# Tile padding, product step grouping, side-work pacing and a split-precision retention value product

A Trainium2 kernel in Tile, reviewed for correctness before it was run.

## The reference

~~~python
import jax
import jax.numpy as jnp
from jax import lax
import numpy as np
D_MODEL = 2048
BATCH = 1
SEQ = 256
DEPTH = 2
HEAD_DIM = 128
ROPE_THETA = 500000.0
ROPE_DIM = HEAD_DIM // 4
N_MEM = 256
X_HEADS = 4
MOBA_HEADS = 8
MOBA_BLOCK = 256
MOBA_TOPK = 3
MOBA_QCHUNK = 32
NSA_HEADS = 8
NSA_GROUPS = 2
NSA_CMP_LEN = 32
NSA_CMP_STRIDE = 16
NSA_SEL_LEN = 64
NSA_TOPK = 16
NSA_WINDOW = 512
NSA_QCHUNK = 64
WIN_QBLOCK = 128
RET_HEADS = 8
RET_DK = 256
RET_DV = 512
RET_CHUNK = 128
RET_THETA = 10000.0
D_FF = 5632
CONV_WIDTH = 3
N_EVEN = (DEPTH + 1) // 2
N_ODD = DEPTH // 2
RMS_EPS = 1e-6
NEG = -1e30
FORCE = 1e9
AB_SIZES = (MOBA_HEADS * HEAD_DIM,) * 3 + (NSA_HEADS * HEAD_DIM,) + (NSA_GROUPS * HEAD_DIM,) * 6 + (NSA_HEADS * 3,)
AB_COLS = sum(AB_SIZES)
C_SIZES = (RET_HEADS * RET_DK,) * 2 + (RET_HEADS * RET_DV,) * 2
C_COLS = sum(C_SIZES)
kernel_name = 'hybrid_moba_nsa_retention_convffn'
def _split(t, sizes):
    out, start = [], 0
    for s in sizes:
        out.append(t[..., start:start + s])
        start += s
    return out
def _rmsnorm(x, g):
    xf = x.astype(jnp.float32)
    y = xf * lax.rsqrt(jnp.mean(jnp.square(xf), axis=-1, keepdims=True) + RMS_EPS)
    return (y * g.astype(jnp.float32)).astype(x.dtype)
def _heads(t, n):
    B, S, _ = t.shape
    return t.reshape(B, S, n, -1).transpose(0, 2, 1, 3)
def _merge(t):
    B, H, S, d = t.shape
    return t.transpose(0, 2, 1, 3).reshape(B, S, H * d)
def _rope(x, positions, rot_dim, theta):
    half = rot_dim // 2
    inv = jnp.float32(theta) ** (-jnp.arange(half, dtype=jnp.float32) / half)
    ang = positions.astype(jnp.float32)[:, None, :, None] * inv
    cos, sin = jnp.cos(ang), jnp.sin(ang)
    xr = x[..., :rot_dim].astype(jnp.float32)
    x1, x2 = xr[..., :half], xr[..., half:]
    rot = jnp.concatenate([x1 * cos - x2 * sin, x1 * sin + x2 * cos], axis=-1).astype(x.dtype)
    if rot_dim == x.shape[-1]:
        return rot
    return jnp.concatenate([rot, x[..., rot_dim:]], axis=-1)
def _moba(q, k, v):
    B, H, S, d = q.shape
    nb = -(-S // MOBA_BLOCK)
    sp = nb * MOBA_BLOCK
    pad = ((0, 0), (0, 0), (0, sp - S), (0, 0))
    q, k, v = jnp.pad(q, pad), jnp.pad(k, pad), jnp.pad(v, pad)
    kb = k.reshape(B, H, nb, MOBA_BLOCK, d)
    vb = v.reshape(B, H, nb, MOBA_BLOCK, d)
    kmean = jnp.mean(kb.astype(jnp.float32), axis=3)
    gate = jnp.einsum('bhsd,bhnd->bhsn', q.astype(jnp.float32), kmean)
    q_blk = jnp.arange(sp) // MOBA_BLOCK
    past = jnp.arange(nb)[None, :] < q_blk[:, None]
    gate = jnp.where(past, gate, NEG)
    kk = min(MOBA_TOPK, nb)
    g_val, g_idx = lax.top_k(gate, kk)
    g_ok = g_val > NEG / 2
    scale = d ** -0.5
    b_i = jnp.arange(B)[:, None, None, None]
    h_i = jnp.arange(H)[None, :, None, None]
    QC = MOBA_QCHUNK
    def chunk(c):
        s0 = c * QC
        qc = lax.dynamic_slice_in_dim(q, s0, QC, axis=2)
        idx = lax.dynamic_slice_in_dim(g_idx, s0, QC, axis=2)
        ok = lax.dynamic_slice_in_dim(g_ok, s0, QC, axis=2)
        k_sel = kb[b_i, h_i, idx]
        v_sel = vb[b_i, h_i, idx]
        own = s0 // MOBA_BLOCK
        k_own = lax.dynamic_index_in_dim(kb, own, axis=2, keepdims=False)
        v_own = lax.dynamic_index_in_dim(vb, own, axis=2, keepdims=False)
        s_sel = jnp.einsum('bhqd,bhqnkd->bhqnk', qc, k_sel).astype(jnp.float32) * scale
        s_sel = jnp.where(ok[..., None], s_sel, NEG).reshape(B, H, QC, kk * MOBA_BLOCK)
        s_own = jnp.einsum('bhqd,bhkd->bhqk', qc, k_own).astype(jnp.float32) * scale
        q_pos = s0 + jnp.arange(QC)
        k_pos = own * MOBA_BLOCK + jnp.arange(MOBA_BLOCK)
        s_own = jnp.where(k_pos[None, :] <= q_pos[:, None], s_own, NEG)
        p = jax.nn.softmax(jnp.concatenate([s_sel, s_own], axis=-1), axis=-1).astype(v.dtype)
        p_sel = p[..., :kk * MOBA_BLOCK].reshape(B, H, QC, kk, MOBA_BLOCK)
        p_own = p[..., kk * MOBA_BLOCK:]
        return (jnp.einsum('bhqnk,bhqnkd->bhqd', p_sel, v_sel)
                + jnp.einsum('bhqk,bhkd->bhqd', p_own, v_own))
    out = lax.map(chunk, jnp.arange(sp // QC))
    out = out.transpose(1, 2, 0, 3, 4).reshape(B, H, sp, d)
    return out[:, :, :S]
def _compress(t, pe, w1, w2):
    B, G, S, d = t.shape
    f = NSA_CMP_LEN // NSA_CMP_STRIDE
    n_sub = S // NSA_CMP_STRIDE
    n_cmp = n_sub - f + 1
    sub = t.reshape(B, G, n_sub, NSA_CMP_STRIDE, d)
    blocks = jnp.concatenate([sub[:, :, i:i + n_cmp] for i in range(f)], axis=3) + pe
    h = jax.nn.silu(blocks.reshape(B, G, n_cmp, NSA_CMP_LEN * d) @ w1)
    return h @ w2
def _nsa(q, k_c, v_c, k_s, v_s, k_w, v_w, gate_logits, positions, pe_k, w1_k, w2_k, pe_v, w1_v, w2_v):
    B, H, S, d = q.shape
    G = NSA_GROUPS
    R = H // G
    f32 = jnp.float32
    scale = d ** -0.5
    pos = jnp.arange(S)
    kc = _compress(k_c, pe_k, w1_k, w2_k)
    vc = _compress(v_c, pe_v, w1_v, w2_v)
    n_cmp = kc.shape[2]
    qg = q.reshape(B, G, R, S, d)
    s_c = jnp.einsum('bgrsd,bgnd->bgrsn', qg, kc).astype(f32) * scale
    c_ok = (jnp.arange(n_cmp) * NSA_CMP_STRIDE + NSA_CMP_LEN - 1)[None, :] <= pos[:, None]
    p_c = jnp.where(c_ok, jax.nn.softmax(jnp.where(c_ok, s_c, NEG), axis=-1), 0.0)
    o_c = jnp.einsum('bgrsn,bgnd->bgrsd', p_c.astype(vc.dtype), vc)
    n_sel = S // NSA_SEL_LEN
    c_start = np.arange(n_cmp) * NSA_CMP_STRIDE
    s_start = np.arange(n_sel) * NSA_SEL_LEN
    cover = (c_start[:, None] < s_start[None, :] + NSA_SEL_LEN) & (c_start[:, None] + NSA_CMP_LEN > s_start[None, :])
    imp = jnp.einsum('bgrsn,nj->bgsj', p_c, jnp.asarray(cover, f32))
    blk = pos // NSA_SEL_LEN
    j = jnp.arange(n_sel)
    forced = (j[None, :] == 0) | (j[None, :] == blk[:, None]) | (j[None, :] == blk[:, None] - 1)
    imp = jnp.where(forced, FORCE, jnp.where(j[None, :] <= blk[:, None], imp, NEG))
    kk = min(NSA_TOPK, n_sel)
    s_val, s_idx = lax.top_k(imp, kk)
    s_ok = s_val > NEG / 2
    q_rot = _rope(q, positions, ROPE_DIM, ROPE_THETA).reshape(B, G, R, S, d)
    k_s = _rope(k_s, positions, ROPE_DIM, ROPE_THETA)
    k_w = _rope(k_w, positions, ROPE_DIM, ROPE_THETA)
    ksb = k_s.reshape(B, G, n_sel, NSA_SEL_LEN, d)
    vsb = v_s.reshape(B, G, n_sel, NSA_SEL_LEN, d)
    b_i = jnp.arange(B)[:, None, None, None]
    g_i = jnp.arange(G)[None, :, None, None]
    QC = NSA_QCHUNK
    def chunk(c):
        s0 = c * QC
        qc = lax.dynamic_slice_in_dim(q_rot, s0, QC, axis=3)
        idx = lax.dynamic_slice_in_dim(s_idx, s0, QC, axis=2)
        ok = lax.dynamic_slice_in_dim(s_ok, s0, QC, axis=2)
        k_sel = ksb[b_i, g_i, idx]
        v_sel = vsb[b_i, g_i, idx]
        sc = jnp.einsum('bgrqd,bgqnkd->bgrqnk', qc, k_sel).astype(f32) * scale
        k_pos = idx[..., None] * NSA_SEL_LEN + jnp.arange(NSA_SEL_LEN)
        q_pos = s0 + jnp.arange(QC)
        valid = ok[..., None] & (k_pos <= q_pos[:, None, None])
        sc = jnp.where(valid[:, :, None], sc, NEG).reshape(B, G, R, QC, kk * NSA_SEL_LEN)
        p = jax.nn.softmax(sc, axis=-1).astype(v_sel.dtype).reshape(B, G, R, QC, kk, NSA_SEL_LEN)
        return jnp.einsum('bgrqnk,bgqnkd->bgrqd', p, v_sel)
    o_s = lax.map(chunk, jnp.arange(S // QC))
    o_s = o_s.transpose(1, 2, 3, 0, 4, 5).reshape(B, G, R, S, d)
    nqb = S // WIN_QBLOCK
    span = NSA_WINDOW + WIN_QBLOCK
    kv_idx = jnp.arange(nqb)[:, None] * WIN_QBLOCK + jnp.arange(span)[None, :]
    padw = ((0, 0), (0, 0), (NSA_WINDOW, 0), (0, 0))
    k_win = jnp.pad(k_w, padw)[:, :, kv_idx]
    v_win = jnp.pad(v_w, padw)[:, :, kv_idx]
    qb = q_rot.reshape(B, G, R, nqb, WIN_QBLOCK, d)
    sw = jnp.einsum('bgrcqd,bgckd->bgrcqk', qb, k_win).astype(f32) * scale
    q_pos = pos.reshape(nqb, WIN_QBLOCK)
    k_pos = kv_idx - NSA_WINDOW
    dist = q_pos[:, :, None] - k_pos[:, None, :]
    w_ok = (dist >= 0) & (dist < NSA_WINDOW) & (k_pos[:, None, :] >= 0)
    p_w = jax.nn.softmax(jnp.where(w_ok, sw, NEG), axis=-1).astype(v_win.dtype)
    o_w = jnp.einsum('bgrcqk,bgckd->bgrcqd', p_w, v_win).reshape(B, G, R, S, d)
    gates = jax.nn.sigmoid(gate_logits.astype(f32)).reshape(B, S, H, 3).transpose(0, 2, 1, 3).reshape(B, G, R, S, 3)
    o = gates[..., 0:1] * o_c + gates[..., 1:2] * o_s + gates[..., 2:3] * o_w
    return o.reshape(B, H, S, d).astype(q.dtype)
def _mixer_ab(h, positions, w_in, pe_k, w1_k, w2_k, pe_v, w1_v, w2_v, w_out):
    mq, mk, mv, nq, nkc, nvc, nks, nvs, nkw, nvw, ng = _split(h @ w_in, AB_SIZES)
    mq = _rope(_heads(mq, MOBA_HEADS), positions, ROPE_DIM, ROPE_THETA)
    mk = _rope(_heads(mk, MOBA_HEADS), positions, ROPE_DIM, ROPE_THETA)
    o_a = _moba(mq, mk, _heads(mv, MOBA_HEADS))
    o_b = _nsa(_heads(nq, NSA_HEADS), _heads(nkc, NSA_GROUPS), _heads(nvc, NSA_GROUPS),
               _heads(nks, NSA_GROUPS), _heads(nvs, NSA_GROUPS), _heads(nkw, NSA_GROUPS),
               _heads(nvw, NSA_GROUPS), ng, positions, pe_k, w1_k, w2_k, pe_v, w1_v, w2_v)
    o = jnp.concatenate([o_a, o_b.astype(o_a.dtype)], axis=1)
    return _merge(o) @ w_out
def _retention(q, k, v):
    B, H, S, dk = q.shape
    dv = v.shape[-1]
    C = RET_CHUNK
    nch = S // C
    log_g = jnp.log(1.0 - jnp.exp2(-5.0 - jnp.arange(H, dtype=jnp.float32)))
    n = jnp.arange(C, dtype=jnp.float32)
    diff = n[:, None] - n[None, :]
    decay = jnp.where(diff >= 0, jnp.exp(jnp.maximum(diff, 0.0) * log_g[:, None, None]), 0.0)
    q_dec = jnp.exp((n + 1.0) * log_g[:, None])[:, :, None]
    k_dec = jnp.exp((C - 1.0 - n) * log_g[:, None])[:, :, None]
    c_dec = jnp.exp(C * log_g)[:, None, None]
    def to_chunks(t):
        return t.reshape(B, H, nch, C, t.shape[-1]).transpose(2, 0, 1, 3, 4)
    def step(state, xs):
        qi, ki, vi = xs
        intra = jnp.einsum('bhnm,bhmv->bhnv', jnp.einsum('bhnd,bhmd->bhnm', qi, ki) * decay, vi)
        cross = jnp.einsum('bhnd,bhdv->bhnv', qi, state) * q_dec
        state = state * c_dec + jnp.einsum('bhmd,bhmv->bhdv', ki * k_dec, vi)
        return state, intra + cross
    state0 = jnp.zeros((B, H, dk, dv), jnp.float32)
    _, out = lax.scan(step, state0, (to_chunks(q), to_chunks(k), to_chunks(v)))
    return out.transpose(1, 2, 0, 3, 4).reshape(B, H, S, dv)
def _mixer_c(h, positions, w_in, gn_gain, w_out):
    f32 = jnp.float32
    q, k, v, g = _split(h @ w_in, C_SIZES)
    q = _rope(_heads(q, RET_HEADS), positions, RET_DK, RET_THETA).astype(f32)
    k = _rope(_heads(k, RET_HEADS), positions, RET_DK, RET_THETA).astype(f32) * RET_DK ** -0.5
    v = _heads(v, RET_HEADS).astype(f32)
    y = _retention(q, k, v)
    mu = jnp.mean(y, axis=-1, keepdims=True)
    var = jnp.mean(jnp.square(y - mu), axis=-1, keepdims=True)
    y = (y - mu) * lax.rsqrt(var + RMS_EPS) * gn_gain.astype(f32)[None, :, None, :]
    y = _merge(y).astype(h.dtype)
    return (jax.nn.silu(g) * y) @ w_out
def _cross_attn(h, mem_n, w_q, w_kv, w_o):
    q = _heads(h @ w_q, X_HEADS)
    k, v = _split(mem_n @ w_kv, (X_HEADS * HEAD_DIM, X_HEADS * HEAD_DIM))
    k, v = _heads(k, X_HEADS), _heads(v, X_HEADS)
    s = jnp.einsum('bhsd,bhmd->bhsm', q, k).astype(jnp.float32) * HEAD_DIM ** -0.5
    p = jax.nn.softmax(s, axis=-1).astype(v.dtype)
    return _merge(jnp.einsum('bhsm,bhmd->bhsd', p, v)) @ w_o
def _conv_ffn(h, w_up, conv_w, conv_b, w_down):
    S = h.shape[1]
    u = h @ w_up
    up = jnp.pad(u, ((0, 0), (CONV_WIDTH - 1, 0), (0, 0)))
    c = conv_b + sum(conv_w[i] * up[:, i:i + S] for i in range(CONV_WIDTH))
    gate, val = _split(c, (D_FF, D_FF))
    return (jax.nn.silu(gate) * val) @ w_down
def setup_inputs(seed: int = 0) -> dict:
    key = jax.random.key(seed)
    ks = jax.random.split(key, 26)
    f32 = jnp.float32
    def nrm(k, shape, scale):
        return jax.random.normal(k, shape, f32) * scale
    def gain(k, shape):
        return 1.0 + nrm(k, shape, 0.02)
    D = D_MODEL
    positions = (jax.random.randint(ks[2], (BATCH, 1), 0, 1024, dtype=jnp.int32)
                 + jnp.arange(SEQ, dtype=jnp.int32)[None, :])
    return {
        'x': nrm(ks[0], (BATCH, SEQ, D), 1.0),
        'mem': nrm(ks[1], (BATCH, N_MEM, D), 1.0),
        'positions': positions,
        'norm_mix': gain(ks[3], (DEPTH, D)),
        'norm_cross': gain(ks[4], (DEPTH, D)),
        'norm_ffn': gain(ks[5], (DEPTH, D)),
        'norm_mem': gain(ks[6], (D,)),
        'norm_final': gain(ks[7], (D,)),
        'w_in_ab': nrm(ks[8], (N_EVEN, D, AB_COLS), D ** -0.5),
        'cmp_pe_k': nrm(ks[9], (N_EVEN, NSA_CMP_LEN, HEAD_DIM), 0.1),
        'cmp_w1_k': nrm(ks[10], (N_EVEN, NSA_CMP_LEN * HEAD_DIM, HEAD_DIM), (NSA_CMP_LEN * HEAD_DIM) ** -0.5),
        'cmp_w2_k': nrm(ks[11], (N_EVEN, HEAD_DIM, HEAD_DIM), HEAD_DIM ** -0.5),
        'cmp_pe_v': nrm(ks[12], (N_EVEN, NSA_CMP_LEN, HEAD_DIM), 0.1),
        'cmp_w1_v': nrm(ks[13], (N_EVEN, NSA_CMP_LEN * HEAD_DIM, HEAD_DIM), (NSA_CMP_LEN * HEAD_DIM) ** -0.5),
        'cmp_w2_v': nrm(ks[14], (N_EVEN, HEAD_DIM, HEAD_DIM), HEAD_DIM ** -0.5),
        'w_out_ab': nrm(ks[15], (N_EVEN, D, D), D ** -0.5),
        'w_in_c': nrm(ks[16], (N_ODD, D, C_COLS), D ** -0.5),
        'ret_gn': gain(ks[17], (N_ODD, RET_HEADS, RET_DV)),
        'w_out_c': nrm(ks[18], (N_ODD, RET_HEADS * RET_DV, D), (RET_HEADS * RET_DV) ** -0.5),
        'w_q_x': nrm(ks[19], (DEPTH, D, X_HEADS * HEAD_DIM), D ** -0.5),
        'w_kv_x': nrm(ks[20], (DEPTH, D, 2 * X_HEADS * HEAD_DIM), D ** -0.5),
        'w_o_x': nrm(ks[21], (DEPTH, X_HEADS * HEAD_DIM, D), (X_HEADS * HEAD_DIM) ** -0.5),
        'w_up': nrm(ks[22], (DEPTH, D, 2 * D_FF), D ** -0.5),
        'conv_w': nrm(ks[23], (DEPTH, CONV_WIDTH, 2 * D_FF), CONV_WIDTH ** -0.5),
        'conv_b': nrm(ks[24], (DEPTH, 2 * D_FF), 0.02),
        'w_down': nrm(ks[25], (DEPTH, D_FF, D), D_FF ** -0.5),
    }
def reference(x, mem, positions, norm_mix, norm_cross, norm_ffn, norm_mem, norm_final,
              w_in_ab, cmp_pe_k, cmp_w1_k, cmp_w2_k, cmp_pe_v, cmp_w1_v, cmp_w2_v, w_out_ab,
              w_in_c, ret_gn, w_out_c, w_q_x, w_kv_x, w_o_x, w_up, conv_w, conv_b, w_down):
    mem_n = _rmsnorm(mem, norm_mem)
    h = x
    for l in range(DEPTH):
        hn = _rmsnorm(h, norm_mix[l])
        if l % 2 == 0:
            e = l // 2
            h = h + _mixer_ab(hn, positions, w_in_ab[e], cmp_pe_k[e], cmp_w1_k[e], cmp_w2_k[e],
                              cmp_pe_v[e], cmp_w1_v[e], cmp_w2_v[e], w_out_ab[e])
        else:
            o = l // 2
            h = h + _mixer_c(hn, positions, w_in_c[o], ret_gn[o], w_out_c[o])
        h = h + _cross_attn(_rmsnorm(h, norm_cross[l]), mem_n, w_q_x[l], w_kv_x[l], w_o_x[l])
        h = h + _conv_ffn(_rmsnorm(h, norm_ffn[l]), w_up[l], conv_w[l], conv_b[l], w_down[l])
    return _rmsnorm(h, norm_final)
_drawn_inputs = setup_inputs
def setup_inputs(seed=0):
    import zlib
    import numpy as np
    out = dict(_drawn_inputs(seed))
    spreads = {}
    factors = {'norm_cross': 8.0,
     'norm_mem': 8.0,
     'norm_final': 8.013,
     'cmp_pe_k': 8.0,
     'ret_gn': 5.89,
     'norm_ffn': 3.492,
     'conv_b': 3.925}
    for name, (base, spread) in spreads.items():
        noise = np.random.default_rng([zlib.crc32(name.encode()), seed]).standard_normal(out[name].shape)
        drawn = base * np.exp(spread * noise) if base else spread * noise
        out[name] = jnp.asarray(drawn.astype(out[name].dtype))
    for name, factor in factors.items():
        out[name] = (out[name] * factor).astype(out[name].dtype)
    return out
~~~

## The kernel before

This version passed the check below.

Parts that the change does not touch are left out, as marked.

~~~python
from contextlib import ExitStack
from collections import deque
from itertools import chain
import numpy as np
import concourse.bass as bass
import concourse.tile as tile
from concourse import mybir
from concourse._compat import with_exitstack
from concourse.masks import make_identity
F32 = mybir.dt.float32
F32R = mybir.dt.float32r
BF16 = mybir.dt.bfloat16
I32 = mybir.dt.int32
AF = mybir.ActivationFunctionType
ALU = mybir.AluOpType
AX = mybir.AxisListType
P = 128
S = 256
D = 2048
ND = D // P
EPS = 1e-6
NEG = -1e30
D_FF = 5632
NFF = D_FF // P
RET_HEADS = 8
FFN_CHUNKS = ((6, 6, 8, 8, 8, 8), (8, 8, 8, 8, 8, 4))
MAGIC = 12582912.0
PAR, PAR_END = {}, 0
for _name, _n in (("mix", 32), ("cross", 32), ("mem", 16), ("ffn", 32), ("gn", 32), ("pe_k", 32),
                  ("pe_v", 32), ("conv0", 352), ("conv1", 352)):
    PAR[_name] = (PAR_END, PAR_END + _n)
    PAR_END += _n
def cols(c0, c1, n):
    return [(c, n) for c in range(c0, c1, n)]
WIDTHS = {
    "w_in_ab": cols(0, 2048, 256) + cols(2048, 3072, 512) + cols(3072, 5376, 256) + [(5376, 280)],
    "w_in_c": cols(0, 4096, 256) + cols(4096, 12288, 512),
    "w_up": cols(0, 2 * D_FF, 256),
    "w_q_x": cols(0, 512, 256),
    "w_kv_x": cols(0, 512, 256) + [(512, 512)],
    "w_out_ab": cols(0, D, 512),
    "w_out_c": cols(0, D, 512),
    "w_o_x": cols(0, D, 512),
    "w_down": cols(0, D, 512),
}
PI_IN = 3.1415925
def pieces(value, n, bits, top):
    out, rest, q = [], float(value), float(top)
    for _ in range(n):
        p = np.floor(rest / q) * q
        out.append(float(p))
        rest -= p
        q /= 2.0**bits
    out.append(float(np.float32(rest)))
    return out
@with_exitstack
def hybrid_kernel(ctx: ExitStack, tc: tile.TileContext, a, out):
    nc = tc.nc
    pe, act, dve, pool = nc.tensor, nc.scalar, nc.vector, nc.gpsimd
    sb = ctx.enter_context(tc.tile_pool(name="sb", bufs=1))
    ps = ctx.enter_context(tc.tile_pool(name="ps", bufs=1, space=bass.MemoryType.PSUM))
    count = [0]
    def new(shape, dt=F32, tag=None, bufs=1):
        count[0] += 1
        name = f"t{count[0]}"
        return sb.tile(shape, dt, name=name, tag=tag or name, bufs=bufs)
    def work(shape=(P, S), tag="w", bufs=12):
        return new(list(shape), F32, tag, bufs)
    def long():
        return new([P, 512], F32, "long", 9)
    def small(n):
        return new([P, n], F32, "small", 12)
    def acc_tile():
        count[0] += 2
        return [ps.tile([P, 512], F32, name=f"acc{count[0] + i}", tag="acc", bufs=4) for i in range(2)]
    def bank():
        count[0] += 1
        return ps.tile([P, 512], F32, name=f"bank{count[0]}", tag="bank", bufs=4)
    def slab_tile():
        return new([P, 2 * S], F32R, "xs", 32)
    ones = new([P, P])
    pool.memset(ones, 1.0)
    ident = new([P, P])
    make_identity(nc, ident)
    eps = new([P, 1])
    pool.memset(eps, EPS)
    ident_bf = new([P, P], BF16)
    stack = new([P, 32])
    def raw_tile():
        return new([P, 1024], F32, "raw", 4)
    par = new([P, PAR_END])
    def load_par(eng, *names):
        c0, c1 = PAR[names[0]][0], PAR[names[-1]][1]
        eng.dma_start(par[:, c0:c1], a["par"][:, c0:c1])
    def gain(name):
        return par[:, PAR[name][0] : PAR[name][1]]
# ... lines 97 to 99 left out
    class Norm:
        def __init__(self):
            self.sq = new([P, 8], F32, "sq", 2)
        def add(self, t, g):
            junk = new([P, 512], F32, "p", 7)
            act.activation(junk, part(t, g), AF.Square, accum_out=self.sq[:, 4 * t + g : 4 * t + g + 1])
        def column(self, c=None):
            v = small(2)
            dve.tensor_reduce(v, self.sq.rearrange("p (t i) -> p t i", t=2), axis=AX.X, op=ALU.add)
            self.c = rsqrt_of(v, D, c)
            return self.c
        def row_steps(self):
# ... lines 112 to 114 left out
            yield
            act.activation(self.r, on_rows(self.c), AF.Copy)
    def rsqrt_col(sums, n):
        b = bank()
        for t in range(2):
            pe.matmul(b[:, t : t + 1], sums[:, t * P : (t + 1) * P], ones[:, 0:1], start=True, stop=True)
        return rsqrt_of(b[:, 0:2], n)
    def rsqrt_of(sums, n, r=None):
        v = small(2)
        dve.tensor_scalar(v, sums, 1.0 / n, EPS, op0=ALU.mult, op1=ALU.add)
        i = new([P, 2], I32, "smalli", 4)
        dve.tensor_scalar(i, v.bitcast(I32), 1, None, op0=ALU.logical_shift_right)
        r = r.bitcast(I32) if r is not None else new([P, 2], I32, "rcol", 4)
        dve.tensor_scalar(r, i, -1.0, 1597463007.0, op0=ALU.mult, op1=ALU.add)
        r = r.bitcast(F32)
        dve.tensor_scalar_mul(v, v, -0.5)
        for _ in range(3):
            q = small(2)
            dve.tensor_mul(q, r, r)
            dve.tensor_mul(q, q, v)
            dve.scalar_tensor_tensor(r, q, 1.5, r, op0=ALU.add, op1=ALU.mult)
        return r
    def on_rows(col):
        b = bank()
        for t in range(2):
            pe.matmul(b[:, t * P : (t + 1) * P], col[:, t : t + 1].to_broadcast([P, P]), ident, start=True, stop=True)
        return b[:, 0:S]
    def xhat_hi(x, h, gcol):
        act.activation(x[:, 0:S], h, AF.Copy, scale=gcol)
    def xhat_lo(x, h, gcol):
        dve.scalar_tensor_tensor(x[:, S:], h, gcol, x[:, 0:S].bitcast(F32), op0=ALU.mult, op1=ALU.subtract)
    def xhat(h, gcol):
        x = slab_tile()
# ... lines 148 to 150 left out
    def split(src):
        x = slab_tile()
        act.activation(x[:, 0:S], src, AF.Copy)
        dve.tensor_sub(x[:, S:], src, x[:, 0:S].bitcast(F32))
        return x
    class Weight:
        def __init__(self, name, k, layer=0):
            self.flat, self.k = a[name][layer], k
        def part(self, s, m, c0, ncol):
            o = self.k * c0 + s * P * ncol
            return self.flat[o : o + P * m * ncol].rearrange("(p f) -> p f", p=P)
    def weights(w, s0, ns, c0, ncol):
        per = 1024 // ncol
        for r0 in range(0, ns, per):
            m = min(per, ns - r0)
            raw, hi, lo = raw_tile(), new([P, 1024], F32R, "whi", 4), new([P, 1024], F32R, "wlo", 4)
            nc.sync.dma_start(raw[:, 0 : m * ncol], w.part(s0 + r0, m, c0, ncol))
            act.activation(hi[:, 0 : m * ncol], raw[:, 0 : m * ncol], AF.Copy)
            dve.tensor_sub(lo[:, 0 : m * ncol], raw[:, 0 : m * ncol], hi[:, 0 : m * ncol].bitcast(F32))
            for i in range(m):
                yield hi[:, i * ncol : (i + 1) * ncol], lo[:, i * ncol : (i + 1) * ncol]
    def product_b(w, xs, c0, evac, s0=0, n=2):
        run(product_b_steps(weights(w, s0, len(xs), c0, 2 * P), xs, evac), n=n)
    side = deque()
    def pump(n=2):
        for g in [side[i] for i in range(min(n, len(side)))]:
            if next(g, run) is run:
                side.remove(g)
    def run(*gens, n=2):
        gens = list(gens)
        while gens:
            for g in list(gens):
                if next(g, run) is run:
                    gens.remove(g)
                pump(n)
    def product_b_steps(ws, xs, evac, groups=None, n=None):
        acc = acc_tile()
        n = n or len(xs)
        for i, ks in enumerate(groups or [range(k, min(k + 4, n)) for k in range(0, n, 4)]):
            k0 = ks[0]
            parts = [next(ws) for _ in ks]
            last = ks[-1] == n - 1
            kj = [(k, j) for k in ks for j in range(2)]
            jk = [(k, j) for j in range(2) for k in ks]
            def upper(order, end):
                for k, j in order:
                    pe.matmul(acc[j], parts[k - k0][0][:, j * P : (j + 1) * P], xs[k], start=(k == 0),
                              stop=(end and k == n - 1))
            def lower(order, end):
                for k, j in order:
                    pe.matmul(acc[j][:, 0:S], parts[k - k0][1][:, j * P : (j + 1) * P], xs[k][:, 0:S], start=False,
                              stop=(end and k == n - 1))
            if i % 2:
                lower(kj, False)
                upper(jk if last else kj, last)
            else:
                upper(kj, False)
                lower(jk if last else kj, last)
            if not last:
                yield
        for j in range(2):
            evac(j, acc[j])
    def product_a(w, xs, c0, ncol, evac, n=2):
        run(product_a_steps(w, xs, c0, ncol, evac), n=n)
    def product_a_steps(w, xs, c0, ncol, evac, s0=0, ws=None, n=None):
        n = n or len(xs)
        ws = ws or weights(w, s0, n, c0, ncol)
        acc = acc_tile()
        def slab(k, t, hi, lo):
            o = acc[t][:, 0:ncol]
            xh, xl = xs[k][:, t * P : (t + 1) * P], xs[k][:, S + t * P : S + (t + 1) * P]
            pe.matmul(o, xh, hi, start=(k == 0), stop=False)
            pe.matmul(o, xh, lo, start=False, stop=False)
            pe.matmul(o, xl, hi, start=False, stop=(k == n - 1))
        for k in range(0, n - 2, 2):
            for i in range(2):
                hi, lo = next(ws)
                for t in range(2):
                    slab(k + i, t, hi, lo)
            yield
        parts = [next(ws), next(ws)]
        for t in range(2):
            for i in range(2):
                slab(n - 2 + i, t, *parts[i])
            evac(t, acc[t][:, 0:ncol])
    def halves(acc):
        t = work()
        act.activation(t, acc[:, S:], AF.Copy)
        u = work()
        dve.tensor_add(u, acc[:, 0:S], t)
# ... lines 241 to 244 left out
    def part(t, g):
        return res[t][:, 512 * g : 512 * g + 512]
    def feed(norm, xs, gains):
        def turn(g):
            yield
# ... lines 250 to 255 left out
        def f(g):
            for t in range(2):
                norm.add(t, g)
            side.append(turn(g))
        return f
    w_ab = Weight("w_in_ab", D)
    xs_mix = []
    x_in = [long().rearrange("p (s t) -> p s t", t=S) for _ in range(ND // 2)]
    held = [[], []]
    SPANS = [range(0, 1), range(1, 2)] + [range(k, k + 2) for k in range(2, ND, 2)]
    ready = [deque(), deque()]
    first = [product_b_steps(iter(ready[i].popleft, None), xs_mix, lambda j, acc, i=i: held[i].append(halves(acc)),
                             groups=SPANS, n=ND) for i in range(2)]
    cst, cmask, tri_f, posi = new([P, 4]), new([P, 2, 16]), work((P, P)), new([P, S], I32, "w", 12)
    def load_x(s0, s1):
        nc.sync.dma_start(x_in[s0 // 2][:, s0 % 2 : s0 % 2 + s1 - s0, :].rearrange("p s t -> p (s t)"),
                          a["x"][:, s0 * S : s1 * S])
    def load_rows(t, g):
        nc.sync.dma_start(part(t, g), a["rows"][t * P : (t + 1) * P, 512 * g : 512 * g + 512])
    engines = {mybir.EngineType.Activation, mybir.EngineType.DVE, mybir.EngineType.PE}
    with tc.manual_schedule(engines=engines):
        warm = bank()
        for _ in range(8):
            pe.matmul(warm[:, 0:P], ones, ones, start=True, stop=True)
        raws = [None, None]
        for ks in SPANS:
            p, m = ks[0] // 2, len(ks)
            c = slice(ks[0] % 4 * 256, ks[0] % 4 * 256 + 256 * m)
            if ks[0] % 4 == 0:
                his = [new([P, 1024], F32R, "whi", 4) for _ in range(2)]
                los = [new([P, 1024], F32R, "wlo", 4) for _ in range(2)]
            if ks[0] in (0, 4, 14):
                raws = [raw_tile() for _ in range(2)]
            elif ks[0] in (8, 10, 12):
                raws = [new([P, 512], F32, "p", 7) for _ in range(2)]
            d = slice(0, 512) if ks[0] in (8, 10, 12) else c
            load_x(ks[0], ks[0] + m)
            for q in range(2):
                (nc.sync if ks[0] else nc.scalar).dma_start(raws[q][:, d], w_ab.part(ks[0] // 4 * 4, 4, 4096 + 256 * q, 256)[:, c])
# ... lines 295 to 351 left out
    pool.dma_start(cst, a["c_cols"])
    def softmax(s, spans, scale=1.0, gate=None):
        p = new([P, 512], F32, "p", 7)
        nm, sm, r = small(2), small(2), small(2)
# ... lines 356 to 367 left out
        return p
    def transposed(p, blocks, width):
        b = bank()
        for i, (t, kb) in enumerate(blocks):
# ... lines 372 to 377 left out
    CAUSAL = ((0, P), (P, 3 * P))
# ... lines 379 to 385 left out
    def causal_t(p):
        return transposed(p, [(0, 0), (0, 1), (0, 2)], 0)
    def pv(o, v, pt, c0, first=True, last=True):
        pe.matmul(o[:, 0:S], v[0][:, c0 : c0 + P], pt[:, 0:S], start=first, stop=False)
        pe.matmul(o[:, P:S], v[1][:, c0 : c0 + P], pt[:, S : 3 * P], start=False, stop=last)
# ... lines 391 to 395 left out
    def mem_rms_steps():
# ... lines 397 to 410 left out
        for t in range(2):
            pe.matmul(b[:, t : t + 1], total[:, t * P : (t + 1) * P], ones[:, 0:1], start=True, stop=True)
        rsqrt_of(b[:, 0:2], D, c)
        yield
        yield
        act.activation(total, on_rows(c), AF.Copy)
        mem_rms.extend((total, c))
    def cross(l, xs, norm, head_done):
        scale = P**-0.5
        qt, kt = [], []
        def ev_q(j, acc):
            q = new([P, S], F32, "k", 12)
            into(q, acc, norm.r)
            qt.append(q)
        xm = []
        w_q, w_kv, w_o = Weight("w_q_x", D, l), Weight("w_kv_x", D, l), Weight("w_o_x", 512, l)
        def mem_steps():
            ms = []
            for p in range(10):
                if p < 8:
                    ms.append(long())
                    nc.sync.dma_start(ms[p], a["mem"][:, 2 * p * S : (2 * p + 2) * S])
                if p > 1:
                    for s in (2 * p - 4, 2 * p - 3):
                        xm.append(xhat(ms[p - 2][:, s % 2 * S : (s % 2 + 1) * S], gain("mem")[:, s : s + 1]))
                yield
        side.extend((norm.row_steps(), mem_steps()))
        for blk in range(2):
            run(product_b_steps(weights(w_q, 0, ND, 2 * P * blk, 2 * P), xs, ev_q), n=4)
        while len(xm) < ND:
            pump(4)
        def ev_k(j, acc):
# ... lines 443 to 446 left out
        def head(h):
            yield
            s = bank()
            for t in range(2):
                pe.matmul(s[:, t * S : (t + 1) * S], qt[h][:, t * P : (t + 1) * P], kt[h], start=True, stop=True)
            p = softmax(s, ((0, S), (S, 2 * S)), scale)
            yield
            yield
# ... lines 455 to 461 left out
                if kb == 0:
                    yield
            os[h] = split(o[:, 0:S])
        for blk in range(2):
            product_b(w_kv, xm, blk * 2 * P, ev_k, n=4)
            side.extend(head(2 * blk + i) for i in range(2))
        v = [long(), long()]
        product_a(w_kv, xm, 512, 512, lambda t, acc: act.activation(v[t], acc, AF.Copy, scale=mem_rms[1][:, t : t + 1]),
                  n=4)
        vs.extend(v)
        while side:
            pump(4)
        out_product(w_o, os, 0, head_done)
    def residual(g, done=None):
        def ev(t, acc):
            dve.tensor_add(part(t, g), part(t, g), acc)
            if t and done is not None:
                done(g)
        return ev
    def out_product(w, xs, s0, done=None):
        for g in range(4):
            run(product_a_steps(w, xs, 512 * g, 512, residual(g, done), s0=s0))
    def mixer_ab(xs, row, col, kcv):
        w = w_ab
        scale = P**-0.5
        cos_k, cos_q, row_q = new([P, S], F32, "tabs", 3), new([P, S], F32, "tabs", 3), new([P, S], F32, "tabs", 3)
        sin_k = new([32, S])
        def start_steps():
            norm = Norm()
            tg = [(t, g) for g in range(4) for t in range(2)]
            for i in range(13):
                if 0 < i < 9:
                    load_rows(*tg[i - 1])
                if i > 4:
                    norm.add(*tg[i - 5])
                yield
            norm.column(col)
            yield
            act.activation(row, on_rows(col), AF.Copy)
            for t in range(2):
                dve.tensor_scalar_mul(vs[:, t, :], vs[:, t, :], col[:, t : t + 1])
            for i in range(2):
                for j in range(2):
                    dve.tensor_mul(kcv[i][:, j, :], held[i][j], row)
            dve.tensor_copy(cos_k, row)
            dve.tensor_mul(cos_k[0:32, :], row[0:32, :], cos_l[0][0:32, :])
            dve.tensor_scalar_mul(cos_q, cos_k, scale)
            dve.tensor_scalar_mul(row_q, row, scale)
            dve.scalar_tensor_tensor(sin_k, sin_l[0][0:32, :], cst[0:32, 2:3], row[0:32, :], op0=ALU.mult, op1=ALU.mult)
        swap = [(i + 16) % 32 for i in range(32)]
        def rotated(dst, u, isq):
            m = work()
            dve.stream_shuffle(m[0:32, :], u[0:32, :], swap)
            dve.tensor_mul(dst, u, cos_q if isq else cos_k)
            dve.scalar_tensor_tensor(m[0:32, :], m[0:32, :], scale if isq else 1.0, sin_k, op0=ALU.mult, op1=ALU.mult)
            dve.tensor_add(dst[0:32, :], dst[0:32, :], m[0:32, :])
        def block(c0, ev):
            product_b(w, xs, c0, ev)
        def compress(i, kind, t, done):
            for _ in range(2):
                yield
            rs = []
            for f in range(8):
                r = new([P, 512], F32, "xs", 32)
                nc.sync.dma_start(r, a["cmp_w1_" + kind][:, 512 * f : 512 * f + 512])
# ... lines 527 to 530 left out
            for f in range(2):
                pe_t = gain("pe_" + kind)[:, 16 * f : 16 * f + 16]
                e = long().rearrange("p (l c) -> p l c", c=32)
                pool.memset(e[:, :, 30:32], 0.0)
                for g in range(2):
# ... lines 536 to 548 left out
            hs4 = work((P, P))
            act.activation(hs4, hq[:, 0:P], AF.Copy)
            yield
            yield
            hp = bank()
            pe.matmul(hp[:, 0:32], hs4, stack, start=True, stop=True)
            yield
            ex = small(32)
            act.activation(ex[:, 0:30], hp[:, 0:30], AF.Exp, scale=-1.0)
            dve.tensor_scalar_add(ex[:, 0:30], ex[:, 0:30], 1.0)
            dve.reciprocal(ex[:, 0:30], ex[:, 0:30])
            if kind == "k":
                hs = small(32)
                dve.tensor_mul(hs[:, 0:30], hp[:, 0:30], ex[:, 0:30])
                yield
                yield
                b = bank()
                pe.matmul(b[:, 0:30], w2, hs[:, 0:30], start=True, stop=True)
                kc = new([P, 2, 15])
                dve.tensor_copy(kc.rearrange("p g n -> p (g n)"), b[:, 0:30])
                done.append(kc)
            else:
# ... lines 571 to 580 left out
                for g in range(2):
                    b = bank()
                    pe.matmul(b[:, 0:P], hss[g].rearrange("p r n -> p (r n)"), w2, start=True, stop=True)
                    vc = new([P, P])
                    dve.tensor_copy(vc, b[:, 0:P])
                    vcs.append(vc)
                done.append(vcs)
        vs = long().rearrange("p (t c) -> p t c", t=2)
        vw = long().rearrange("p (t c) -> p t c", t=2)
        ks = [long().rearrange("p (g n) -> p g n", g=2) for _ in range(2)]
        gate = new([P, 2, 24])
        def ev_w(t, acc):
            act.activation(vw[:, t, :], acc[:, 0:256], AF.Copy, scale=col[:, t : t + 1])
            dve.tensor_scalar(gate[:, t, :], acc[:, 256:280], col[:, t : t + 1], -1.0, op0=ALU.mult, op1=ALU.mult)
        comp = []
        side.extend((start_steps(), setup_steps(), angle_steps(0, posi)))
        side.append(compress(0, "k", kcv[0], comp))
        product_a(w, xs, 4864, 256, lambda t, acc: act.activation(vs[:, t, :], acc, AF.Copy))
        product_a(w, xs, 5376, 280, ev_w)
        act.activation(gate, gate, AF.Exp)
        dve.tensor_scalar_add(gate, gate, 1.0)
        dve.reciprocal(gate, gate)
        side.append(compress(1, "v", kcv[1], comp))
        block(4608, lambda j, acc: rotated(ks[0][:, j, :], halves(acc), False))
        block(5120, lambda j, acc: rotated(ks[1][:, j, :], halves(acc), False))
        gate_v = gate.rearrange("p t (h c) -> p t h c", c=3)
        def nsa_queries(g, blk, qr, qu):
            def ev(j, acc):
# ... lines 609 to 611 left out
                q1 = new([P, S], F32, "k", 12)
                rotated(q1, u, True)
                qu.append(q0)
                qr.append(q1)
            block(3072 + (2 * g + blk) * 2 * P, ev)
        def nsa_group(g, qr, qu):
# ... lines 618 to 623 left out
            for t in range(2):
                for r in range(4):
                    pe.matmul(scv[:, t, r, 0:15], qu[r][:, t * P : (t + 1) * P], comp[0][:, g, :], start=True, stop=True)
            e = work((P, 2, 4, 16))
            pcp = work((P, 2, 4, 32))
            pool.memset(pcp, 0.0)
            for t in range(2):
                dve.tensor_add(e[:, t, :, 0:15], scv[:, t, :, 0:15],
                               cmask[:, t, 0:15].unsqueeze(1).to_broadcast([P, 4, 15]))
            mx = small(8)
            mxv = mx.rearrange("p (t r) -> p t r", t=2)
            dve.tensor_reduce(mxv, e[:, :, :, 0:15], axis=AX.X, op=ALU.max)
            dve.tensor_scalar_max(mx, mx, -1e29)
            for t in range(2):
                dve.tensor_sub(e[:, t, :, 0:15], e[:, t, :, 0:15],
                               mxv[:, t, :].unsqueeze(2).to_broadcast([P, 4, 15]))
            act.activation(e[:, :, :, 0:15], e[:, :, :, 0:15], AF.Exp)
            sm = small(8)
            smv = sm.rearrange("p (t r) -> p t r", t=2)
            dve.tensor_reduce(smv, e[:, :, :, 0:15], axis=AX.X, op=ALU.add)
            dve.tensor_scalar_max(sm, sm, 1e-30)
            dve.reciprocal(sm, sm)
            dve.tensor_mul(smv, smv, gate_v[:, :, 4 * g : 4 * g + 4, 0])
            for t in range(2):
                dve.tensor_mul(pcp[:, t, :, 0:15], e[:, t, :, 0:15],
                               smv[:, t, :].unsqueeze(2).to_broadcast([P, 4, 15]))
            side.extend(nsa_head(g, r, qr[r]) for r in range(4))
            for _ in range(6):
                yield
            b = bank()
            for t in range(2):
                pe.transpose(b[:, t * P : (t + 1) * P], pcp[:, t].rearrange("p r n -> p (r n)"), ident)
            pct = work()
            dve.tensor_copy(pct, b[:, 0:S])
            pcts[g] = pct
        def nsa_head(g, r, q):
            h = 4 * g + r
            p_s = causal(q, ks[0][:, g, :], gate_v[:, :, h, 1])
            p_w = causal(q, ks[1][:, g, :], gate_v[:, :, h, 2])
            yield
            yield
            t_s = causal_t(p_s)
            yield
            t_w = causal_t(p_w)
            yield
            while len(comp) < 2 or g not in pcts:
                yield
            vc = comp[1]
            o = bank()
            pe.matmul(o[:, 0:S], vc[g][32 * r : 32 * r + 32, :], pcts[g][32 * r : 32 * r + 32, :], start=True, stop=False)
            pv(o, (vs[:, 0], vs[:, 1]), t_s, g * P, first=False, last=False)
            pv(o, (vw[:, 0], vw[:, 1]), t_w, g * P, first=False)
            os[8 + h] = split(o[:, 0:S])
        def moba_head(i, q, k, v):
            yield
            yield
            p = causal(q, k)
            yield
            yield
            t = causal_t(p)
            yield
            o = bank()
            pv(o, v, t, (i % 4) * P)
            os[i] = split(o[:, 0:S])
        os, pcts = [None] * 16, {}
# ... lines 689 to 693 left out
        for quad in range(2):
            v = [long(), long()]
            product_a(w, xs, 2048 + quad * 512, 512,
                      lambda t, acc: act.activation(v[t], acc, AF.Copy, scale=col[:, t : t + 1]))
            for pair in range(2):
                i0 = 4 * quad + 2 * pair
                qs, kk = [], []
                def evq(j, acc):
                    q = new([P, S], F32, "k", 12)
                    rotated(q, halves(acc), True)
                    qs.append(q)
                def evk(j, acc):
                    k = new([P, S], F32, "k", 12)
                    rotated(k, halves(acc), False)
                    kk.append(k)
                block(i0 * P, evq)
# ... lines 710 to 712 left out
        return order, os
    def ffn(l, xs, norm, done=None, last=None):
        side.append(norm.row_steps())
        cp = conv[l]
        w_up, w_down = Weight("w_up", D, l), Weight("w_down", D_FF, l)
        def convolved(acc, j):
            t = work()
            act.activation(t, acc[:, S:], AF.Copy)
            u = long()[:, 0 : S + 2]
            pool.memset(u[:, 0:2], 0.0)
            dve.tensor_add(t, acc[:, 0:S], t)
            dve.tensor_mul(u[:, 2:], t, norm.r)
            c = work()
            act.activation(c, u[:, 2:], AF.Identity, bias=cp[:, 3, j : j + 1], scale=cp[:, 2, j : j + 1])
            dve.scalar_tensor_tensor(c, u[:, 1 : S + 1], cp[:, 1, j : j + 1], c, op0=ALU.mult, op1=ALU.add)
            dve.scalar_tensor_tensor(c, u[:, 0:S], cp[:, 0, j : j + 1], c, op0=ALU.mult, op1=ALU.add)
            return c
        def up(s0, n):
# ... lines 731 to 747 left out
        for n in FFN_CHUNKS[l]:
            os = up(s0, n)
            if prev is not None:
                out_product(w_down, prev[1], prev[0])
            prev = (s0, os)
            s0 += n
        if last is None:
            out_product(w_down, prev[1], prev[0], done)
        else:
            last(w_down, prev[1], prev[0])
    def mixer_c(xs, norm, done):
        w = Weight("w_in_c", D)
        w_out = Weight("w_out_c", 2 * D)
        cos_r, sin_r = new([P, S], F32, "tabs", 3), new([P, S], F32, "tabs", 3)
        def start_steps():
            yield from norm.row_steps()
            dve.tensor_mul(cos_r, cos_l[1], norm.r)
            dve.tensor_mul(sin_r, sin_l[1], norm.r)
        side.append(start_steps())
        def rot_block(c0):
            us = []
            product_b(w, xs, c0, lambda j, acc: us.append(halves(acc)))
            r = long().rearrange("p (d n) -> p d n", d=2)
            m = work()
            dve.tensor_mul(r[:, 0, :], us[0], cos_r)
            dve.tensor_mul(m, us[1], sin_r)
            dve.tensor_sub(r[:, 0, :], r[:, 0, :], m)
            m = work()
            dve.tensor_mul(r[:, 1, :], us[0], sin_r)
            dve.tensor_mul(m, us[1], cos_r)
            dve.tensor_add(r[:, 1, :], r[:, 1, :], m)
            return r
        def head(h, os):
            dec = new([P, S], F32, "k", 12)
            pool.dma_start(dec, a["c_decay"][h])
            q = rot_block(h * 2 * P)
            k = rot_block(D + h * 2 * P)
            v = [long(), long()]
            def ev_v(t, acc):
                sm = small(1)
                act.activation(v[t], acc, AF.Identity, scale=norm.c[:, t : t + 1], accum_out=sm)
                dve.tensor_scalar_mul(sm, sm, -1.0 / 512)
                dve.tensor_scalar_add(v[t], v[t], sm)
            product_a(w, xs, 2 * D + h * 512, 512, ev_v)
            y = [long(), long()]
            ready = []
            def attend():
                sp = bank()
                for d in range(2):
                    pe.matmul(sp[:, 0:S], k[:, d, 0:P], q[:, d, :], start=(d == 0), stop=(d == 1))
                for d in range(2):
                    pe.matmul(sp[:, S : S + P], k[:, d, P:], q[:, d, P:], start=(d == 0), stop=(d == 1))
                pr = new([P, 512], F32, "p", 7)
                dve.tensor_mul(pr[:, 0:S], sp[:, 0:S], dec)
                dve.tensor_mul(pr[:, S : S + P], sp[:, S : S + P], dec[:, 0:P])
                yield
                yield
                ssq = small(2)
                for t in range(2):
                    b = bank()
                    pe.matmul(b, pr[:, t * P : (t + 1) * P], v[0], start=True, stop=(t == 0))
                    if t:
                        pe.matmul(b, pr[:, S : S + P], v[1], start=False, stop=True)
                    act.activation(y[t], b, AF.Copy)
                    act.activation(new([P, 512], F32, "p", 7), y[t], AF.Square, accum_out=ssq[:, t : t + 1])
                ready.append(rsqrt_of(ssq, 512))
            side.append(attend())
            sg = [new([P, 512], F32, "p", 7) for _ in range(2)]
            product_a(w, xs, 2 * D + 4096 + h * 512, 512,
                      lambda t, acc: act.activation(sg[t], acc, AF.Silu, scale=norm.c[:, t : t + 1]))
            def gated():
                while not ready:
                    yield
                for t in range(2):
                    dve.scalar_tensor_tensor(y[t], y[t], ready[0][:, t : t + 1], sg[t], op0=ALU.mult, op1=ALU.mult)
                yield
                yield
                for s in range(4):
                    b = bank()
                    for t in range(2):
                        pe.transpose(b[:, t * P : (t + 1) * P], y[t][:, s * P : (s + 1) * P], ident)
                    os[4 * (h % 2) + s] = xhat(b[:, 0:S], gain("gn")[:, 4 * h + s : 4 * h + s + 1])
                    if s == 1:
                        yield
            side.append(gated())
        prev = None
        for hp in range(RET_HEADS // 2):
            os = [None] * 8
            head(2 * hp, os)
            head(2 * hp + 1, os)
            if prev is not None:
                out_product(w_out, prev[1], prev[0])
            prev = (8 * hp, os)
# ... lines 841 to 846 left out
    def stage(gains):
        norm, xs = Norm(), [None] * ND
        return norm, xs, feed(norm, xs, gains)
    def mix_out(g, os, done):
        w = Weight("w_out_ab", D)
        ws = chain(weights(w, 8, 8, g * 512, 512), weights(w, 0, 8, g * 512, 512))
        return product_a_steps(None, os, 0, 512, residual(g, done), ws=ws, n=ND)
    def layers():
        os = Ordered(*mixer_ab(xs_mix, row, col, kcv))
        norm, xs, done = stage(gain("cross"))
        run(mix_out(0, os, done), mix_out(1, os, done))
        assert not any(x is None for x in os.os)
        side.extend((angle_steps(1), mem_rms_steps()))
        for g in range(2, 4):
            run(mix_out(g, os, done), n=4)
        n_ffn, xs_f, done = stage(gain("ffn"))
        cross(0, xs, norm, done)
        n_mix, xs_m, done = stage(gain("mix")[:, ND:])
        ffn(0, xs_f, n_ffn, done)
        norm, xs, done = stage(gain("cross")[:, ND:])
        mixer_c(xs_m, n_mix, done)
        n_ffn, xs_f, done = stage(gain("ffn")[:, ND:])
        cross(1, xs, norm, done)
        norm = Norm()
        gains = [long() for _ in range(4)]
        for g in range(4):
            pool.dma_start(gains[g], a["norm_final"][g * 512 : (g + 1) * 512].partition_broadcast(P))
        def finish(w, xs, s0):
            ws = {}
            for g in range(4):
                for k in (0, 2):
                    raw = raw_tile()
                    nc.sync.dma_start(raw, w.part(s0 + k, 2, 512 * g, 512))
                    if g > 1:
                        hi, lo = new([P, 1024], F32R, "whi", 4), new([P, 1024], F32R, "wlo", 4)
                        act.activation(hi, raw, AF.Copy)
                        dve.tensor_sub(lo, raw, hi.bitcast(F32))
                        for i in range(2):
                            c = slice(512 * i, 512 * i + 512)
                            ws[g, k + i] = hi[:, c], lo[:, c]
                    else:
                        for i in range(2):
                            c = slice(512 * i, 512 * i + 512)
                            hi, lo = slab_tile(), slab_tile()
                            act.activation(hi, raw[:, c], AF.Copy)
                            dve.tensor_sub(lo, raw[:, c], hi.bitcast(F32))
                            ws[g, k + i] = hi, lo
            act.activation(small(1), eps, AF.Sqrt)
            accs = [acc_tile(), acc_tile()]
            outs = {0: accs[0] + accs[1], 1: [bank() for _ in range(4)]}
# ... lines 897 to 974 left out
def kernel(**inputs):
# ... lines 976 to 981 left out
    for name, v in data.items():
        arrays[f"in_{name}_dram"] = v
        args[name] = nc.dram_tensor(f"in_{name}_dram", v.shape, mybir.dt.from_np(v.dtype), kind="ExternalInput").ap()
    out = nc.dram_tensor("out_0_dram", (1, S, D), F32, kind="ExternalOutput").ap()
# ... lines 986 to 990 left out
~~~

## The change

The change pads narrow two-dimensional tiles to 64-byte rows. It regroups the column products into two spans of eight slabs, with the high and low passes as separate steps, so the number of side-work turns per product stays at four. It moves the row-norm squares two turns later so they do not wait on the row loads, and publishes the compressed-attention probabilities two turns later. In the retention mixer it replaces the full fp32 probability-value product with three F32R products over high and low parts.

~~~diff
--- before.py
+++ after.py
@@ -62,8 +62,12 @@
     count = [0]
     def new(shape, dt=F32, tag=None, bufs=1):
         count[0] += 1
         name = f"t{count[0]}"
+        unit = 64 // mybir.dt.size(dt)
+        if len(shape) == 2 and shape[1] % unit:
+            full = [shape[0], -(-shape[1] // unit) * unit]
+            return sb.tile(full, dt, name=name, tag=tag or name, bufs=bufs)[:, 0 : shape[1]]
         return sb.tile(shape, dt, name=name, tag=tag or name, bufs=bufs)
     def work(shape=(P, S), tag="w", bufs=12):
         return new(list(shape), F32, tag, bufs)
     def long():
@@ -185,9 +189,9 @@
                 pump(n)
     def product_b_steps(ws, xs, evac, groups=None, n=None):
         acc = acc_tile()
         n = n or len(xs)
-        for i, ks in enumerate(groups or [range(k, min(k + 4, n)) for k in range(0, n, 4)]):
+        for i, ks in enumerate(groups or (range(0, 8), range(8, 16))):
             k0 = ks[0]
             parts = [next(ws) for _ in ks]
             last = ks[-1] == n - 1
             kj = [(k, j) for k in ks for j in range(2)]
@@ -201,11 +205,15 @@
                     pe.matmul(acc[j][:, 0:S], parts[k - k0][1][:, j * P : (j + 1) * P], xs[k][:, 0:S], start=False,
                               stop=(end and k == n - 1))
             if i % 2:
                 lower(kj, False)
+                if groups is None:
+                    yield
                 upper(jk if last else kj, last)
             else:
                 upper(kj, False)
+                if groups is None:
+                    yield
                 lower(jk if last else kj, last)
             if not last:
                 yield
         for j in range(2):
@@ -488,13 +496,13 @@
         sin_k = new([32, S])
         def start_steps():
             norm = Norm()
             tg = [(t, g) for g in range(4) for t in range(2)]
-            for i in range(13):
+            for i in range(15):
                 if 0 < i < 9:
                     load_rows(*tg[i - 1])
-                if i > 4:
-                    norm.add(*tg[i - 5])
+                if i > 6:
+                    norm.add(*tg[i - 7])
                 yield
             norm.column(col)
             yield
             act.activation(row, on_rows(col), AF.Copy)
@@ -654,8 +662,10 @@
             for t in range(2):
                 pe.transpose(b[:, t * P : (t + 1) * P], pcp[:, t].rearrange("p r n -> p (r n)"), ident)
             pct = work()
             dve.tensor_copy(pct, b[:, 0:S])
+            yield
+            yield
             pcts[g] = pct
         def nsa_head(g, r, q):
             h = 4 * g + r
             p_s = causal(q, ks[0][:, g, :], gate_v[:, :, h, 1])
@@ -781,14 +791,15 @@
             dec = new([P, S], F32, "k", 12)
             pool.dma_start(dec, a["c_decay"][h])
             q = rot_block(h * 2 * P)
             k = rot_block(D + h * 2 * P)
-            v = [long(), long()]
+            vh, vl = [[new([P, 512], F32R, *tag) for _ in range(2)] for tag in (("vh", 2), ("long", 9))]
             def ev_v(t, acc):
-                sm = small(1)
-                act.activation(v[t], acc, AF.Identity, scale=norm.c[:, t : t + 1], accum_out=sm)
+                sm, v = small(1), new([P, 512], F32, "p", 7)
+                act.activation(v, acc, AF.Identity, scale=norm.c[:, t : t + 1], accum_out=sm)
                 dve.tensor_scalar_mul(sm, sm, -1.0 / 512)
-                dve.tensor_scalar_add(v[t], v[t], sm)
+                act.activation(vh[t], v, AF.Identity, bias=sm)
+                dve.scalar_tensor_tensor(vl[t], v, sm, vh[t].bitcast(F32), op0=ALU.add, op1=ALU.subtract)
             product_a(w, xs, 2 * D + h * 512, 512, ev_v)
             y = [long(), long()]
             ready = []
             def attend():
@@ -799,16 +810,21 @@
                     pe.matmul(sp[:, S : S + P], k[:, d, P:], q[:, d, P:], start=(d == 0), stop=(d == 1))
                 pr = new([P, 512], F32, "p", 7)
                 dve.tensor_mul(pr[:, 0:S], sp[:, 0:S], dec)
                 dve.tensor_mul(pr[:, S : S + P], sp[:, S : S + P], dec[:, 0:P])
+                ph, pl = new([P, 512], F32R, "p", 7), new([P, 512], F32R, "p", 7)
+                act.activation(ph[:, 0 : S + P], pr[:, 0 : S + P], AF.Copy)
+                dve.tensor_sub(pl[:, 0 : S + P], pr[:, 0 : S + P], ph[:, 0 : S + P].bitcast(F32))
                 yield
                 yield
                 ssq = small(2)
                 for t in range(2):
                     b = bank()
-                    pe.matmul(b, pr[:, t * P : (t + 1) * P], v[0], start=True, stop=(t == 0))
-                    if t:
-                        pe.matmul(b, pr[:, S : S + P], v[1], start=False, stop=True)
+                    blocks = [(t * P, 0), (S, 1)][: t + 1]
+                    for c0, i in blocks:
+                        for p_, v_ in ((ph, vh), (ph, vl), (pl, vh)):
+                            pe.matmul(b, p_[:, c0 : c0 + P], v_[i], start=(i == 0 and p_ is ph and v_ is vh),
+                                      stop=(c0 == blocks[-1][0] and p_ is pl))
                     act.activation(y[t], b, AF.Copy)
                     act.activation(new([P, 512], F32, "p", 7), y[t], AF.Square, accum_out=ssq[:, t : t + 1])
                 ready.append(rsqrt_of(ssq, 512))
             side.append(attend())
~~~

## The check

The check is the build for the chip, then a run in the instruction-level simulator with its race detector on. The run must end, and the outputs must be finite and agree with the reference within bounds. The ways it can end:

A. it passes
B. a data race: two accesses to the same memory (SBUF, PSUM or DRAM) that nothing orders, a PSUM bank conflict among them
C. a semaphore race: a wait that different increments can meet, or an increment or clear that is not ordered with a wait and can change what the wait sees
D. deadlock or hang: instructions wait on each other for ever, whether the build finds the cycle, the simulator stops, or the run times out
E. NaN or inf turns up in an output or on the way
F. wrong values: finite, but they differ from the reference by more than the check allows
G. a read of memory that was never written or still holds another tile's data, or an access out of bounds
H. the build refuses the kernel: no space, an operand or instruction that the hardware rules do not allow, or a check of the builder such as low-precision accumulation
I. the chip stops the program with an error

## The review, before the run

The kernel is emitted by generators. `run` steps a product and `pump(n)` then steps the first `n` side generators, so the emission order of a write and its reader depends on turn counts. Tile orders a read only after writes emitted before it. The turn counts are therefore the first risk.

**`start_steps` against `ev_w` (least trusted).** `col` is written by `norm.column(col)`. `ev_w` reads it as `scale=col[:, t : t + 1]` and again in the `gate` scaling.
- `start_steps` is created in `mixer_ab` and is first in the `side.extend(...)` there, so it gets one call per pump.
- `product_a_steps` with 16 slabs yields for `k in range(0, 14, 2)`, which is 7 times. Its evacuation is in the 8th `next`.
- The 4864 product gives 8 pumps. The 5376 product gives 7 more before `ev_w` is emitted, so `start_steps` has had 15 calls by then.
- Before the change, `range(13)` used calls 1 to 13, call 14 emitted `norm.column(col)`, and call 15 emitted the rest. `ev_w` followed with no turn to spare after that.
- After it, `range(15)` uses calls 1 to 15. Call 15 is `i == 14`, which only adds the last square. `norm.column(col)` is call 16, in the pump after `ev_w`.

Both uses of `col` in `ev_w` are thus emitted before its first write. No shown line writes `col` earlier, and nothing in the diff adds a pump to `product_a`. A hidden earlier write of `col` would be the only rescue, and it would hold a wrong value. Tile gives a slot at the first write, so the read may be refused while building. If it gets through, the memory is NaN.

**Other readers of `start_steps`.** `cos_k` and `sin_k` now come at call 17, in the first pump of `block(4608, ...)`. Its evacuation is in the 4th `next`, so they are in time. `kcv` also moves to call 17. `compress(0)` sits fourth in `side`, and its margin depends on hidden lengths.

**Product regrouping.** There were 3 yields and a final step, and there still are, so `norm.r` and side work keep their turns. All shown callers have 16 slabs. Eight slabs at 256 columns take two `whi` and two `wlo` buffers of four, and group 0 is fully emitted before group 1 needs more than four. `start=(k == 0)` falls on the first upper matmul of each bank. In group 1, lower passes come first and the final upper pass carries `stop`.

`xs[8..15]` is now read at the third `next`, where `xs[12..15]` used to wait for the fourth. `turn(3)` gets one call after `done(3)` and two more before that. The six hidden lines fit a generator that finishes in three calls, so this is probably safe.

**Retention split.** `vh` has two buffers, and the matmuls in `attend` that read them are emitted during the gate product, before the next head writes. `vl` takes the two `long` slots that `v` held. `p` has seven buffers: `v`, `pr`, `ph`, `pl`, the square outputs and `sg` have staggered lives, and no cycle appears. Each bank has one `start`, at block 0 with `ph` and `vh`. The Trainium skill's PSUM page says the first matmul of a group must clear the written bits and the rest accumulate, and this does so. Reads of `ph` and `pl` stop at column 384, which is what is written. Dropping only low-times-low is harmless numerically.

**Padding.** `new` returns an AP slice; rearrange, bitcast and slicing of APs are already used. Only small tiles grow, and `PAR_END` is 912, a multiple of 16. `vh` adds 4 KiB per partition. My visible sum is near 200 KiB of about 208 usable by the SBUF page, so space is tight but not shown to overflow.

**`pcts` delay.** Heads wait on `g not in pcts`, and `nsa_group` adds its heads to `side` behind itself. It keeps advancing, so there is no endless wait.

Chances: A 0.10, B 0.02, C 0.01, D 0.05, E 0.18, F 0.03, G 0.49, H 0.11, I 0.01.
Forecast: G

## The result

The version read memory that it had not written, or went out of bounds.

~~~text
RuntimeError: Attempt to read data for sbuf tensor t79_395 (id: 79) accessed memory that's uninitialized
~~~

## The repair

A later version passed the same check. Against the failing version:

~~~diff
--- before.py
+++ after.py
@@ -491,23 +491,23 @@
             run(product_a_steps(w, xs, 512 * g, 512, residual(g, done), s0=s0))
     def mixer_ab(xs, row, col, kcv):
         w = w_ab
         scale = P**-0.5
         cos_k, cos_q, row_q = new([P, S], F32, "tabs", 3), new([P, S], F32, "tabs", 3), new([P, S], F32, "tabs", 3)
         sin_k = new([32, S])
         def start_steps():
             norm = Norm()
             tg = [(t, g) for g in range(4) for t in range(2)]
-            for i in range(15):
+            for i in range(14):
                 if 0 < i < 9:
                     load_rows(*tg[i - 1])
-                if i > 6:
-                    norm.add(*tg[i - 7])
+                if i > 5:
+                    norm.add(*tg[i - 6])
                 yield
             norm.column(col)
             yield
             act.activation(row, on_rows(col), AF.Copy)
             for t in range(2):
                 dve.tensor_scalar_mul(vs[:, t, :], vs[:, t, :], col[:, t : t + 1])
             for i in range(2):
                 for j in range(2):
                     dve.tensor_mul(kcv[i][:, j, :], held[i][j], row)
~~~

## Why

The fault lies in the pacing of `start_steps`, in these lines of the failing version:

- `for i in range(15):`
- `norm.add(*tg[i - 7])`, guarded by `if i > 6:`

**The reader.** `ev_w` reads `col` twice: as `scale=col[:, t : t + 1]` for `vw`, and in the scaling of `gate`. It is the evacuation of the second product, `product_a(w, xs, 5376, 280, ev_w)`. A product over 16 slabs yields for `k in range(0, n - 2, 2)`, which is seven times, and evacuates in its eighth step. `run` pumps the side work after each step. The product at 4864 therefore gives eight pumps, and the product at 5376 gives seven more before `ev_w` is emitted. That makes 15 pumps.

**The writer.** The write of `col` in the shown lines is `norm.column(col)`. `start_steps` heads its `side.extend`, and each of these pumps steps the first two generators, so with at most one generator ahead of it in `side` it advances once per pump. The three versions compare as follows.

| Version | Loop calls | `norm.column(col)` | Against `ev_w` |
|---|---|---|---|
| before | 1 to 13 | call 14 | emitted before it, one turn spare |
| failing | 1 to 15 | call 16 | emitted after it |
| repaired | 1 to 14 | call 15 | emitted before it, no turn spare |

In the failing version call 15 only adds the last square and yields. Call 16 comes in the pump that follows the final step of the 5376 product. `ev_w` is thus emitted before `col` has been written. Dependencies follow emission order, so nothing can make the read wait for a write that comes later. The simulator then finds an SBUF tensor that holds nothing: `accessed memory that's uninitialized`.

**The repair.** `range(14)` brings `norm.column(col)` to call 15, in the last pump before `ev_w`. The lines `if i > 5:` and `norm.add(*tg[i - 6])` go with it, so that the eight squares still fall on `i` from 6 to 13. Each square now comes five turns after its row load, against four originally and six in the failing version.

This cures the fault rather than silencing the check. The write of `col` precedes the read in the emitted program, so the read gets its dependency and the right value. The order still rests on a turn count with no assertion behind it in the shown lines, and one more turn would break it again.

The repair leaves the padding in `new`, the two-span product grouping, the two yields before `pcts[g] = pct`, and the split retention product as they were. That version passes, so none of them causes the failure by itself.

**Not settled.** The message names `t79_395`, and the numbering runs through lines that are left out, so the name cannot be tied to `col` by counting. Whether `side` is empty when `mixer_ab` starts is not visible either. The runs agree with 15 calls before `ev_w`: a write at call 15 passes and one at call 16 fails. The same delay also moves `row`, `kcv` and the tables by two calls, from 15 to 17; the repaired version has them at 16. An early read of `kcv` in `compress` cannot be excluded from the shown lines, though the `col` read alone is enough.

## On a chip

By the code, yes: the read stands before the write in the program, so `vw` and `gate` would be scaled by whatever bytes the slot held, and the outputs would most likely be wrong with no error. No skill page states what unwritten SBUF holds, and this was not run on a chip.

## The review in hindsight

The review found the fault and chose its letter. The deciding step was the count of pumps against calls: 15 pumps come before `ev_w`, while "`norm.column(col)` is call 16, in the pump after `ev_w`".

There are two small gaps. "so it gets one call per pump" takes for granted that `side` held at most one generator ahead of `start_steps`, which the shown lines do not prove; the runs on either side of the limit agree with it. And "with no turn to spare after that" is right for the rest of `start_steps` at call 15, but it leaves unsaid that `col` itself, written at call 14, had one turn of slack. A change of one turn would have kept `col` in time, and that is the repair.

Naming the build as a possible place of refusal was a guess. The message is of a read of uninitialised data.

## What to carry to other kernels

Where generators interleave the emission of instructions, a reader is safe only if its writer is emitted first, so any change in the number of yields needs a recount against every consumer of what the generator writes that does not itself wait for the write, as the heads here wait on `g not in pcts`. Count the steps of the foreground loop up to the first reader and the calls of the side generator up to the write, and compare the two numbers. When a delay is added to hide latency, work out the slack first: here `col` had one turn, the change took two, and the version that took one passed.
